# A change to a kernel

A Trainium2 kernel in Tile. Each change is traced through the code before it is run; then its result is given, and at the end why.

## The inputs

From the reference program:

~~~python
D_MODEL = 2048
BATCH = 1
SEQ = 1024
DEPTH = 1
PLE_DIM = 256
ATTN_WIDTH = D_MODEL // 2
POOL_WIDTH = D_MODEL - ATTN_WIDTH
HEAD_DIM = 64
N_HEADS = ATTN_WIDTH // HEAD_DIM
N_KV_HEADS = max(1, N_HEADS // 8)
KV_GROUP = N_HEADS // N_KV_HEADS
WINDOW = 128
BLOCK = WINDOW
POOL_WINDOWS = (2, 4, 8, 16)
N_POOL_GROUPS = len(POOL_WINDOWS)
POOL_GROUP_DIM = POOL_WIDTH // N_POOL_GROUPS
REL_BUCKETS = 32
REL_MAX_DIST = 128
LN_EPS = 1e-5
DEEPNORM_ALPHA = (2.0 * DEPTH) ** 0.25
DEEPNORM_BETA = (8.0 * DEPTH) ** -0.25
Q_COLS = N_HEADS * HEAD_DIM
KV_COLS = N_KV_HEADS * HEAD_DIM
SPLIT_SIZES = (Q_COLS, KV_COLS, KV_COLS, ATTN_WIDTH, POOL_WIDTH, POOL_WIDTH)
SPLIT_POINTS = tuple(int(c) for c in np.cumsum(SPLIT_SIZES)[:-1])
IN_COLS = int(sum(SPLIT_SIZES))
kernel_name = "hymba_swa_sink_pool_deepnorm"
_drawn_inputs = setup_inputs
def setup_inputs(seed: int = 0) -> dict:
    key = jax.random.key(seed)
    ks = jax.random.split(key, 14)
    f32 = jnp.float32
    x = jax.random.normal(ks[0], (BATCH, SEQ, D_MODEL), f32)
    p = jax.random.normal(ks[1], (DEPTH, BATCH, SEQ, PLE_DIM), f32)
    w_in = jax.random.normal(ks[2], (DEPTH, D_MODEL, IN_COLS), f32) * D_MODEL ** -0.5
    b_in = jax.random.normal(ks[3], (DEPTH, IN_COLS), f32) * 0.02
    w_out = jax.random.normal(ks[4], (DEPTH, D_MODEL, D_MODEL), f32) * (D_MODEL ** -0.5 * DEEPNORM_BETA)
    attn_sinks = jax.random.normal(ks[5], (DEPTH, N_HEADS), f32) * 0.5
    rel_bias = jax.random.normal(ks[6], (REL_BUCKETS, N_HEADS), f32) * 0.1
    w_pool = jax.random.normal(ks[7], (DEPTH, N_POOL_GROUPS, POOL_GROUP_DIM, POOL_GROUP_DIM), f32) * POOL_GROUP_DIM ** -0.5
    pool_scale = 1.0 + 0.1 * jax.random.normal(ks[8], (DEPTH, POOL_WIDTH), f32)
    w_ple = jax.random.normal(ks[9], (DEPTH, PLE_DIM, D_MODEL), f32) * PLE_DIM ** -0.5
    w_gate_ple = jax.random.normal(ks[10], (DEPTH, D_MODEL, D_MODEL), f32) * D_MODEL ** -0.5
    ln_gain = 1.0 + 0.02 * jax.random.normal(ks[11], (DEPTH, D_MODEL), f32)
    ln_bias = 0.02 * jax.random.normal(ks[12], (DEPTH, D_MODEL), f32)
    return {"x": x, "p": p, "w_in": w_in, "b_in": b_in, "w_out": w_out,
            "attn_sinks": attn_sinks, "rel_bias": rel_bias, "w_pool": w_pool,
            "pool_scale": pool_scale, "w_ple": w_ple, "w_gate_ple": w_gate_ple,
            "ln_gain": ln_gain, "ln_bias": ln_bias}
def setup_inputs(seed=0):
    import zlib
    import numpy as np
    out = dict(_drawn_inputs(seed))
    spreads = {}
    factors = {'b_in': 8.0,
     'attn_sinks': 61.315,
     'rel_bias': 26.333,
     'pool_scale': 3.58,
     'ln_gain': 8.44,
     'ln_bias': 8.442}
    for name, (base, spread) in spreads.items():
        noise = np.random.default_rng([zlib.crc32(name.encode()), seed]).standard_normal(out[name].shape)
        drawn = base * np.exp(spread * noise) if base else spread * noise
        out[name] = __import__('jax').numpy.asarray(drawn.astype(out[name].dtype))
    for name, factor in factors.items():
        out[name] = (out[name] * factor).astype(out[name].dtype)
    return out
~~~

## The kernel

This version passes the check below.

~~~python
from contextlib import ExitStack
import numpy as np
import concourse.bass as bass
import concourse.tile as tile
from concourse import mybir
from concourse.masks import make_identity
F32 = mybir.dt.float32
F32R = mybir.dt.float32r
AF = mybir.ActivationFunctionType
ALU = mybir.AluOpType
PSUM = bass.MemoryType.PSUM
P = 128
T = 512
D = 2048
NB = 16
ALPHA = 2.0 ** 0.25
EPS = 1e-5
NEG = -1e30
Q0, KB, VB, GA0, U0, GP0 = 0, 8, 9, 10, 18, 26
C_BIN, C_PS, C_G, C_B, C_SINK, C_HEAD, C_N = 0, 34, 42, 58, 74, 138, 202
class Layer:
    def __init__(self, ctx, tc, x, p, win, wgate, wout, wple, wpool, cst, rel, out):
        self.tc, self.nc = tc, tc.nc
        self.x, self.p, self.wple, self.wpool, self.rel, self.out = x, p, wple, wpool, rel, out
        pool = lambda n, b, **k: ctx.enter_context(tc.tile_pool(name=n, bufs=b, **k))
        self.fix = pool("fix", 1)
        self.wraw = pool("wraw", 4)
        self.wsp = pool("wsp", 3)
        self.slots = pool("slots", 42)
        self.sm = pool("sm", 4)
        self.ps = pool("ps", 1, space=PSUM)
        self.stream = []
        for h in range(2):
            src = []
            first = [KB, VB, Q0] if h == 0 else [KB, VB]
            src += [(win, b, k) for k in range(2) for b in first]
            for j in range(8):
                if j or len(first) == 2:
                    src += [(win, Q0 + j, k) for k in range(2)]
                src += [(wgate, 2 * j + i, k) for i in range(2) for k in range(2)]
            src += [(win, GA0 + j, k) for j in range(8) for k in range(2)]
            src += [(wout, j, 0) for j in range(NB)]
            src += [(win, U0 + j, k) for j in range(8) for k in range(2)]
            src += [(win, GP0 + j, k) for j in range(8) for k in range(2)]
            src += [(wout, j, 1) for j in range(NB)]
            self.stream += src
        self.keep = {len(self.stream) - NB + j: (self.fix, f"xh{j}", f"xl{j}") for j in range(8)}
        self.keep[2] = (self.fix, "ehi", "elo")
        self.stream += [(wout, j, 1) for j in range(8, NB)]
        self.raw, self.unit = {}, {}
        self.n_dma = self.n_split = self.n_used = 0
        self.clock = 0
        self.todo = {}
        self.n = 0
        nc = self.nc
        self.cst = self.fix.tile([P, C_N], F32, name="cst")
        self.cst_src = cst
        self.xt = {}
    def name(self, s):
        self.n += 1
        return f"{s}_{self.n}"
    def slot(self, dt=F32):
        return self.slots.tile([P, T + 16], dt, name=self.name("s"), tag="s")
    def small(self, w):
        return self.sm.tile([P, 16], F32, name=self.name("m"), tag="m")[:, :w]
    def bank(self, tag, bufs, shape=(P, T)):
        return self.ps.tile(list(shape), F32, name=self.name(tag), tag=tag, bufs=bufs)
    def c(self, i, n=1):
        return self.cst[:, i : i + n]
    def tt(self, out, a, b, op, eng=None):
        (eng or self.nc.vector).tensor_tensor(out=out, in0=a, in1=b, op=op)
    def ident_act(self, out, a, bias=0.0, scale=1.0):
        self.nc.scalar.activation(out, a, AF.Identity, bias=bias, scale=scale)
    def lo(self, out, a, hi, eng=None):
        self.tt(out, a, hi.bitcast(F32), ALU.subtract, eng)
    def after(self, n, fn):
        self.todo.setdefault(self.clock + n, []).append(fn)
    def tick(self):
        self.clock += 1
        for fn in self.todo.pop(self.clock, []):
            fn()
    def drain(self):
        while self.todo:
            self.tick()
    def load_to(self, n):
        while self.n_dma < min(n, len(self.stream)):
            w, b, k = self.stream[self.n_dma]
            r = self.wraw.tile([P, 1024], F32, name=self.name("raw"), tag="raw")
            self.nc.sync.dma_start(out=r, in_=w[b, k])
            self.raw[self.n_dma] = r
            self.n_dma += 1
    def split_to(self, n):
        while self.n_split < min(n, len(self.stream)):
            self.load_to(self.n_split + 1)
            r = self.raw.pop(self.n_split)
            self.unit[self.n_split] = self.split_unit(r, self.keep.get(self.n_split))
            self.n_split += 1
    def split_unit(self, r, place=None, parts=1):
        pool, *tags = place or (self.wsp, "whi", "wlo")
        hi, lo = (pool.tile([P, 1024], F32R, name=self.name(t), tag=t) for t in tags)
        n = 1024 // parts
        for i in range(parts):
            f = slice(i * n, i * n + n)
            self.nc.scalar.copy(out=hi[:, f], in_=r[:, f])
            self.lo(lo[:, f], r[:, f], hi[:, f])
        return hi, lo
    def next_unit(self):
        k = self.n_used
        self.n_used += 1
        self.split_to(k + 3)
        self.load_to(k + 5)
        return self.unit.pop(k)
    def mm3(self, ps, w, x, start, stop):
        (wh, wl), (xh, xl) = w, x
        mm = self.nc.tensor.matmul
        mm(ps, wh, xh, start=start, stop=False)
        mm(ps, wh, xl, start=False, stop=False)
        mm(ps, wl, xh, start=False, stop=stop)
    def project(self, xs, units=2, nblk=1):
        outs = [self.bank(*(("mm", 3) if i < 2 else ("pv", 1))) for i in range(nblk)]
        for u in range(units):
            ws = [self.next_unit() for _ in range(nblk)]
            for k in range(8):
                for o, (wh, wl) in zip(outs, ws):
                    s = slice(k * P, (k + 1) * P)
                    kt = u * 8 + k
                    self.mm3(o, (wh[:, s], wl[:, s]), xs[kt], kt == 0, kt == 8 * units - 1)
                if k * nblk // 4 != (k * nblk + nblk) // 4:
                    self.tick()
        return outs
    def load_x(self, h, u):
        r = self.wraw.tile([P, 2, T], F32, name=self.name("xraw"), tag="raw")
        self.nc.sync.dma_start(out=r, in_=self.x[h, u])
        return r
    def split_x(self, r, u):
        hi = self.fix.tile([P, 2, T], F32R, name=self.name("xh"), tag=f"xh{u}")
        lo = self.fix.tile([P, 2, T], F32R, name=self.name("xl"), tag=f"xl{u}")
        self.nc.scalar.copy(out=hi, in_=r)
        self.lo(lo, r, hi)
        for k in range(2):
            self.xt[2 * u + k] = (hi[:, k, :], lo[:, k, :])
    def split_slots(self, src, eng=None):
        hi, lo = self.slot(F32R), self.slot(F32R)
        self.nc.scalar.copy(out=hi[:, :T], in_=src)
        self.lo(lo[:, :T], src, hi[:, :T], eng)
        return hi[:, :T], lo[:, :T]
    def keys(self, h, kps, vps):
        nc = self.nc
        if h:
            for t in self.ks:
                nc.scalar.copy(out=t[:, 0:P], in_=t[:, T : T + P].bitcast(F32))
            nc.scalar.copy(out=self.vs[:, 0], in_=self.vs[:, 4].bitcast(F32))
        kf = self.slot()
        self.ident_act(kf[:, :T], kps, self.c(C_BIN + KB))
        for g in range(2):
            s = slice(64 * g, 64 * g + 64)
            kh, kl = self.ks[2 * g], self.ks[2 * g + 1]
            for d in range(2):
                o = slice(64 * d, 64 * d + 64)
                nc.scalar.copy(out=kh[o, P : P + T], in_=kf[s, :T])
            for d in range(2):
                o = slice(64 * d, 64 * d + 64)
                if o == s:
                    self.lo(kl[o, P : P + T], kf[s, :T], kh[s, P : P + T])
            o = slice(64 - 64 * g, 128 - 64 * g)
            self.lo(kl[o, P : P + T], kf[s, :T], kh[s, P : P + T])
        vf = self.slot()
        self.ident_act(vf[:, :T], vps, self.c(C_BIN + VB))
        def tv():
            ps = self.bank("tr", 2, (P, 4, 2, 64))
            for b in range(4):
                nc.tensor.transpose(ps[:, b].rearrange("p g d -> p (g d)"), vf[:, b * P : (b + 1) * P], self.ident)
            hi = self.vs[:, 1:5, :, 0:64]
            nc.scalar.copy(out=hi, in_=ps)
            self.lo(self.vs[:, 1:5, :, 64:128], ps, hi)
        self.after(1, tv)
    def heads(self, h, j, qps):
        nc, g = self.nc, j // 4
        rq = self.slot()
        self.ident_act(rq[:, :T], qps, self.b8[:, j : j + 1], 0.125)
        qs = [self.slot(F32R), self.slot(F32R)]
        a, b = slice(0, 64), slice(64, 128)
        nc.scalar.copy(out=qs[0][a, :T], in_=rq[a, :T])
        self.lo(qs[0][b, :T], rq[a, :T], qs[0][a, :T])
        nc.scalar.copy(out=qs[1][b, :T], in_=rq[b, :T])
        self.lo(qs[1][a, :T], rq[b, :T], qs[1][b, :T])
        bias = self.slot()
        bias = bias[:, :T].rearrange("p (e k) -> p e k", e=2)
        nc.sync.dma_start(out=bias, in_=self.rel[j])
        kh, kl = self.ks[2 * g], self.ks[2 * g + 1]
        st = self.sm.tile([P, 64], F32, name=self.name("st"), tag="st", bufs=3)
        mx, neg, sk, den, rec = (st[:, 8 * i : 8 * i + 8] for i in range(5))
        sc = [self.slot() for _ in range(4)]
        sc = [s[:, :T].rearrange("p (e k) -> p e k", e=2) for s in sc]
        pt = {}
        pre = self.slot()
        pv = {}
        def k0(bq):
            return P if h == 0 and bq == 0 else 0
        def score(bq):
            ps = self.bank("sc", 2, (P, 2, 256))
            z = k0(bq)
            for e in range(2):
                q = qs[e][:, bq * P : (bq + 1) * P]
                for i, kk in enumerate((kh, kl)):
                    nc.tensor.matmul(ps[:, e, z:], q, kk[:, bq * P + z : bq * P + 256], start=i == 0, stop=i == 1)
            for e in range(2):
                nc.vector.tensor_tensor_reduce(
                    out=sc[bq][:, e, z:], in0=ps[:, e, z:], in1=bias[:, e, z:], op0=ALU.add, op1=ALU.max, scale=1.0,
                    scalar=self.c(C_SINK + 8 * j + 2 * bq + e), accum_out=mx[:, 2 * bq + e : 2 * bq + e + 1])
        def shift():
            nc.vector.tensor_scalar(out=neg, in0=mx, scalar1=-1.0, scalar2=None, op0=ALU.mult)
            self.tt(sk, self.c(C_SINK + 8 * j, 8), neg, ALU.add)
            nc.scalar.activation(sk, sk, AF.Exp)
        def softmax(bq):
            z, h2 = k0(bq), slice(2 * bq, 2 * bq + 2)
            for e in range(2):
                i = 2 * bq + e
                nc.scalar.activation(sc[bq][:, e, z:], sc[bq][:, e, z:], AF.Exp, bias=neg[:, i : i + 1],
                                     accum_out=den[:, i : i + 1])
            self.tt(den[:, h2], den[:, h2], sk[:, h2], ALU.add)
            nc.vector.reciprocal(out=rec[:, h2], in_=den[:, h2])
            old, cur = sc[bq][:, :, 0:P], sc[bq][:, :, P:]
            if z == 0:
                self.tt(cur, old, cur, ALU.add, nc.gpsimd)
            for e in range(2):
                i = 2 * bq + e
                nc.gpsimd.tensor_scalar(out=cur[:, e], in0=cur[:, e], scalar1=rec[:, i : i + 1],
                                        scalar2=1.0, op0=ALU.mult, op1=ALU.mult)
        def trans(bq):
            if bq % 2 == 0:
                pt[0] = self.bank("tr", 2)
            ps = pt[0]
            for e in range(2):
                o = (2 * (bq % 2) + e) * P
                nc.tensor.transpose(ps[:, o : o + P], sc[bq][:, e, P:], self.ident)
            if bq % 2 == 0:
                return
            hi, lo = self.slot(), self.slot()
            nc.scalar.copy(out=hi.bitcast(F32R)[:, :T], in_=ps)
            self.tt(lo[:, :T], ps, hi[:, :T], ALU.subtract)
            for i, a in enumerate((hi, lo)):
                for side in range(2):
                    o = self.slot(F32R)
                    a4, o4 = (t[:, :T].rearrange("p (c q) -> p c q", c=4) for t in (a, o))
                    sign = 1 if side else -1
                    nc.gpsimd.affine_select(out=o4, in_=a4, pattern=[[0, 4], [sign, P]], compare_op=ALU.is_ge, fill=0.0,
                                            base=0 if side else -1, channel_multiplier=-sign)
                    pt[bq // 2, side, i] = o
        def value(bq):
            if bq % 2 == 0:
                pv[0] = self.bank("pv", 1, (P, 2, 2, P))
            ps = pv[0]
            z = k0(bq) // P
            o = 256 * (bq % 2)
            ms = [(s, i) for s in range(z, 2) for i in range(2)]
            for s, i in ms:
                nc.tensor.matmul(ps[:, bq % 2], self.vs[:, bq + s, g, :], pt[bq // 2, s, i][:, o : o + 256],
                                 start=(s, i) == ms[0], stop=(s, i) == ms[-1])
            if bq % 2 == 1:
                low = self.slot()
                low = low[0:64, :T].rearrange("p (b e q) -> p b e q", b=2, e=2)
                nc.scalar.copy(out=low, in_=ps[64:128])
                f = slice((bq - 1) * P, (bq + 1) * P)
                for e in range(2):
                    o = pre[64 * e : 64 * e + 64, f].rearrange("p (b q) -> p b q", b=2)
                    self.tt(o, ps[0:64, :, e], low[:, :, e], ALU.add)
        for bq in range(4):
            self.after(2 + bq, lambda bq=bq: score(bq))
        self.after(5, shift)
        for bq in range(4):
            self.after(6 + bq // 2, lambda bq=bq: softmax(bq))
            self.after(8 + 2 * (bq // 2), lambda bq=bq: trans(bq))
            self.after(11 + bq, lambda bq=bq: value(bq))
        return pre[:, :T]
    def pool_u(self, h, j, ps):
        nc, g = self.nc, j // 2
        w = 2 << g
        u = self.slot()
        if h == 0:
            nc.gpsimd.memset(u[:, 0:16], 0.0)
        else:
            nc.gpsimd.tensor_copy(out=u[:, 0:16], in_=self.tail[:, j])
        self.ident_act(u[:, 16:], ps, self.c(C_BIN + U0 + j))
        if h == 0:
            nc.gpsimd.tensor_copy(out=self.tail[:, j], in_=u[:, T : T + 16])
        cur, d, first = u, 1, 1
        while d < w:
            nxt = self.slot()
            end = 2 * d == w
            f = 16 if end else first
            self.tt(nxt[:, f:], cur[:, f:], cur[:, f - d : T + 16 - d], ALU.add, nc.gpsimd)
            cur, d = nxt, 2 * d
            first = first + d
        if h == 0:
            self.tt(cur[:, 16 : 16 + 16], cur[:, 16 : 16 + 16], self.c(C_HEAD + 16 * g, 16), ALU.mult, nc.gpsimd)
        df = self.slot()
        nc.vector.scalar_tensor_tensor(out=df[:, :T], in0=cur[:, 16:], scalar=1.0 / w, in1=u[:, 16:],
                                       op0=ALU.mult, op1=ALU.subtract)
        return self.split_slots(df[:, :T])
    def mix(self, g, diffs, wp):
        pres = []
        wh, wl = wp
        for e in range(2):
            ps = self.bank("tr", 2)
            for k in range(2):
                w = tuple(t.rearrange("p (g k d) -> p g k d", g=2, k=2)[:, g % 2, k, e * P : (e + 1) * P] for t in (wh, wl))
                self.mm3(ps, w, diffs[k], k == 0, k == 1)
            o = self.slot()
            self.ident_act(o[:, :T], ps, 0.0, self.c(C_PS + 2 * g + e))
            pres.append(o[:, :T])
        return pres
    def extra(self, src):
        r = self.wraw.tile([P, 1024], F32, name=self.name("raw"), tag="raw")
        self.nc.sync.dma_start(out=r, in_=src)
        hi = self.fix.tile([P, 1024], F32R, name=self.name("ehi"), tag="ehi")
        lo = self.fix.tile([P, 1024], F32R, name=self.name("elo"), tag="elo")
        self.nc.scalar.copy(out=hi, in_=r)
        self.lo(lo, r, hi)
        return hi, lo
    def gated(self, pre, ps, col, parts=1):
        sg, hi, lo = self.slot(), self.slot(F32R), self.slot(F32R)
        n = T // parts
        for i in range(parts):
            f = slice(i * n, i * n + n)
            self.nc.scalar.activation(sg[:, f], ps[:, f], AF.Silu, bias=self.c(C_BIN + col))
            self.tt(sg[:, f], sg[:, f], pre[:, f], ALU.mult, self.nc.gpsimd if parts == 1 else None)
            self.nc.scalar.copy(out=hi[:, f], in_=sg[:, f])
            self.lo(lo[:, f], sg[:, f], hi[:, f])
        return hi[:, :T], lo[:, :T]
    def embed(self, xs, j, wp, pp):
        nc = self.nc
        ps, = self.project(xs)
        pl = self.bank("sc", 2)
        for k in range(2):
            self.mm3(pl, tuple(t[:, j % 4, k] for t in wp), pp[k], k == 0, k == 1)
        sg, xx = self.slot()[:, :T], self.slot()[:, :T]
        self.tt(xx, xs[j][0].bitcast(F32), xs[j][1].bitcast(F32), ALU.add, nc.gpsimd)
        nc.scalar.activation(sg, ps, AF.Sigmoid)
        self.tt(sg, sg, pl, ALU.mult)
        nc.vector.scalar_tensor_tensor(out=xx, in0=xx, scalar=ALPHA, in1=sg, op0=ALU.mult, op1=ALU.add)
        return xx
    def norm_begin(self, cols, r, order):
        f = cols
        self.ln = dict(n=f.stop - f.start, f=f, d={}, first=[], s=None, todo=[r[j][:, f] for j in order])
    def norm_lower(self, upto, eng):
        L = self.ln
        for d in L["todo"][L["done"] : upto]:
            self.tt(d, d, L["s"], ALU.subtract, eng)
        L["done"] = max(upto, L["done"])
    def norm_add(self, r, j, ps, last=False):
        L, n, nc = self.ln, self.ln["n"], self.nc
        d = r[j][:, L["f"]]
        self.tt(d, d, ps, ALU.add)
        L["d"][j] = d
        if L["s"] is None:
            L["first"].append(d)
            k = len(L["first"])
            if k == 2:
                L["sum"] = self.slot()[:, :n]
                self.tt(L["sum"], L["first"][0], d, ALU.add, nc.gpsimd)
            elif 2 < k <= 4:
                self.tt(L["sum"], L["sum"], d, ALU.add, nc.gpsimd)
            return
        self.norm_lower(len(L["d"]) + 2, nc.gpsimd)
        self.tt(L["sum"], L["sum"], d, ALU.add)
        self.norm_square(d, nc.vector if last else nc.gpsimd)
    def norm_square(self, d, eng):
        L, n = self.ln, self.ln["n"]
        q = self.slot()[:, :n]
        self.nc.scalar.activation(q, d, AF.Square)
        if "sq" not in L:
            L["sq"] = q
        else:
            self.tt(L["sq"], L["sq"], q, ALU.add, eng)
    def norm_shift(self):
        nc, L, n = self.nc, self.ln, self.ln["n"]
        ps = self.bank("sc", 2)[:, :n]
        nc.tensor.matmul(ps, self.ones4, L["sum"], start=True, stop=True)
        sh = self.slot()[:, :n]
        nc.scalar.copy(out=sh, in_=ps)
        L["s"] = sh
        nc.vector.scalar_tensor_tensor(out=L["sum"], in0=sh, scalar=-4.0, in1=L["sum"], op0=ALU.mult, op1=ALU.add)
        k = L["done"] = len(L["first"])
        self.norm_lower(k + 2, nc.vector)
        for i, d in enumerate(L["first"]):
            self.tt(d, d, sh, ALU.subtract)
            if i >= 4:
                self.tt(L["sum"], L["sum"], d, ALU.add)
            self.norm_square(d, nc.gpsimd)
    def norm_stats(self, L):
        nc, n = self.nc, L["n"] // P
        ps = self.bank("sc", 2, (P, 8))
        for i, a in enumerate((L["sum"], L["sq"])):
            for b in range(n):
                nc.tensor.matmul(ps[:, 4 * i + b : 4 * i + b + 1], a[:, b * P : (b + 1) * P], self.onecol,
                                 start=True, stop=True)
        st = self.sm.tile([P, 64], F32, name=self.name("st"), tag="st", bufs=3)
        mu, eq, msq, var, rstd, nmr = (st[:, 4 * i : 4 * i + n] for i in range(6))
        nc.vector.tensor_copy(out=mu, in_=ps[:, 0:n])
        self.tt(msq, mu, mu, ALU.mult)
        nc.vector.tensor_copy(out=eq, in_=ps[:, 4 : 4 + n])
        nc.vector.scalar_tensor_tensor(out=var, in0=eq, scalar=EPS, in1=msq, op0=ALU.add, op1=ALU.subtract)
        self.tt(rstd, var, self.mhalf[:, :n], ALU.pow, nc.gpsimd)
        nc.vector.scalar_tensor_tensor(out=nmr, in0=mu, scalar=-1.0, in1=rstd, op0=ALU.mult, op1=ALU.mult)
        for i, a in enumerate((rstd, nmr)):
            dg = self.slot()[:, : n * P].rearrange("p (b t) -> p b t", b=n)
            for b in range(n):
                if i == 0:
                    nc.vector.tensor_scalar(out=dg[:, b], in0=self.ident, scalar1=a[:, b : b + 1], scalar2=None, op0=ALU.mult)
                else:
                    nc.scalar.activation(dg[:, b], self.ident, AF.Copy, scale=a[:, b : b + 1])
            ps = self.bank("sc", 2)[:, : n * P]
            nc.tensor.matmul(ps, self.ones, dg.rearrange("p b t -> p (b t)"), start=True, stop=True)
            L["ab"[i]] = ps
    def norm_evac(self, L, which="ab"):
        for i in which:
            o = self.slot()[:, : L["n"]]
            self.nc.scalar.copy(out=o, in_=L[i])
            L[i] = o
    def norm_out(self, L, h, j, eng):
        nc, n = self.nc, L["n"]
        d = L["d"].pop(j)
        self.tt(d, d, L["a"], ALU.mult)
        self.tt(d, d, L["b"], ALU.add, eng)
        self.ident_act(d, d, self.c(C_B + j), self.c(C_G + j))
        (nc.sync if h else nc.scalar).dma_start(out=self.out[h, j, :, L["f"]], in_=d)
    def run(self):
        nc, tc = self.nc, self.tc
        fix = self.fix
        warm = fix.tile([P, 256], F32R, name="warm", tag="xl7")
        nc.vector.memset(warm.bitcast(F32), 0.0)
        wps = self.bank("tr", 2)[:, :256]
        for i in range(14):
            nc.tensor.matmul(wps, warm[:, :P], warm, start=True, stop=True)
        head = [self.wraw.tile([P, 1024], F32, name=self.name("raw"), tag="raw") for _ in range(2)]
        x0 = self.wraw.tile([P, 2, T], F32, name=self.name("xraw"), tag="raw")
        ld = nc.sync.dma_start
        for c in range(2):
            s = slice(512 * c, 512 * c + 512)
            for i in range(2):
                w, b, k = self.stream[i]
                ld(out=head[i][:, s], in_=w[b, k][:, s])
                if i == 0:
                    ld(out=x0[:, c], in_=self.x[0, 0, :, c])
        w, b, k = self.stream[2]
        xh = fix.tile([P, 2, T], F32R, name=self.name("xh"), tag="xh0")
        xl = fix.tile([P, 2, T], F32R, name=self.name("xl"), tag="xl0")
        self.n_dma = self.n_split = 2
        self.unit[0] = tuple(self.wsp.tile([P, 1024], F32R, name=self.name(t), tag=t) for t in ("whi", "wlo"))
        self.unit[1] = tuple(self.wsp.tile([P, 1024], F32R, name=self.name(t), tag=t) for t in ("whi", "wlo"))
        for c in range(2):
            f = slice(512 * c, 512 * c + 512)
            for i in range(2):
                hi, lo = self.unit[i]
                nc.scalar.copy(out=hi[:, f], in_=head[i][:, f])
                if i == 0:
                    nc.vector.tensor_copy(out=xh[:, c], in_=x0[:, c])
                    self.lo(xl[:, c], x0[:, c], xh[:, c])
                self.lo(lo[:, f], head[i][:, f], hi[:, f])
        for k in range(2):
            self.xt[k] = (xh[:, k, :], xl[:, k, :])
        self.split_to(3)
        nc.sync.dma_start(out=self.cst, in_=self.cst_src)
        for u in range(1, 8):
            self.split_x(self.load_x(0, u), u)
        self.ident = fix.tile([P, P], F32, name="ident")
        make_identity(nc, self.ident)
        self.ones4 = fix.tile([P, P], F32, name="ones4")
        nc.gpsimd.memset(self.ones4, 1.0 / 512)
        self.ones = fix.tile([P, P], F32, name="ones")
        nc.gpsimd.memset(self.ones, 1.0)
        self.onecol = fix.tile([P, 1], F32, name="onecol")
        nc.gpsimd.memset(self.onecol, 1.0 / D)
        self.mhalf = fix.tile([P, 4], F32, name="mhalf")
        nc.gpsimd.memset(self.mhalf, -0.5)
        self.b8 = fix.tile([P, 8], F32, name="b8")
        nc.gpsimd.tensor_scalar(out=self.b8, in0=self.c(C_BIN, 8), scalar1=0.125, scalar2=1.0, op0=ALU.mult, op1=ALU.mult)
        self.ks = [fix.tile([P, T + P], F32R, name=f"ks{i}") for i in range(4)]
        self.vs = fix.tile([P, 5, 2, P], F32R, name="vs")
        self.tail = fix.tile([P, 8, 16], F32, name="tail")
        for h in range(2):
            self.half(h)
        self.drain()
    def half(self, h):
        nc = self.nc
        xs = [self.xt[k] for k in range(NB)]
        kps, vps, *qps = self.project(xs, nblk=2 if h else 3)
        self.keys(h, kps, vps)
        pr = self.wraw.tile([P, 2, T], F32, name=self.name("praw"), tag="raw")
        nc.sync.dma_start(out=pr, in_=self.p[h])
        pp = [self.split_slots(pr[:, k, :]) for k in range(2)]
        pa, r = [], []
        for j in range(8):
            pa.append(self.heads(h, j, (qps or self.project(xs)).pop()))
            if j % 2 == 0:
                wp = [t.rearrange("p (b k m) -> p b k m", b=4, k=2) for t in self.extra(self.wple[j // 2])]
            for i in range(2 * j, 2 * j + 2):
                r.append(self.embed(xs, i, wp, pp))
        cc = []
        for j in range(8):
            ps, = self.project(xs)
            cc.append(self.gated(pa[j], ps, GA0 + j, 1 + j // 7))
        for j in range(NB):
            ps, = self.project(cc, units=1)
            self.tt(r[j], r[j], ps, ALU.add)
        pm, dl = [], []
        for j in range(8):
            if j % 4 == 0:
                wp = self.extra(self.wpool[j // 4])
            ps, = self.project(xs)
            dl.append(self.pool_u(h, j, ps))
            if j % 2:
                self.after(7, lambda g=j // 2, d=tuple(dl[-2:]), wp=wp: pm.extend(self.mix(g, d, wp)))
        cc = []
        while len(pm) < 0:
            self.tick()
        for j in range(8):
            ps, = self.project(xs)
            cc.append(self.gated(pm[j], ps, GP0 + j, 1 + j // 7))
        order = list(range(NB))
        if h == 0:
            self.norm_begin(slice(0, T), r, order)
            for i, j in enumerate(order):
                if j % 2 == 0:
                    self.split_x(self.load_x(1, j // 2), j // 2)
                ps, = self.project(cc, units=1)
                self.norm_add(r, j, ps)
                if i == 3:
                    self.after(2, self.norm_shift)
            L = self.ln
            self.after(4, lambda: self.norm_stats(L))
            self.after(5, lambda: self.norm_evac(L))
            for j in range(NB):
                self.after(6 + j // 2, lambda j=j: self.norm_out(L, 0, j, nc.gpsimd if j % 2 else nc.vector))
            return
        kept = {}
        for half in range(2):
            f = slice(256 * half, 256 * half + 256)
            if half:
                order = [j + 8 * k for j in range(8) for k in range(2)]
            self.norm_begin(f, r, order)
            for i, j in enumerate(order):
                w = kept[j] if half and j < 8 else self.next_unit()
                if not half and j < 8:
                    kept[j] = w
                ps = self.bank(*(("mm", 3) if i % 5 < 3 else ("tr", 2)))[:, :256]
                for k in range(8):
                    s = slice(k * P, (k + 1) * P)
                    self.mm3(ps, (w[0][:, s], w[1][:, s]), tuple(c[:, f] for c in cc[k]), k == 0, k == 7)
                self.norm_add(r, j, ps, last=half and i >= 14)
                if i == 3:
                    self.after(2, self.norm_shift)
                self.tick()
            L = self.ln
            if half == 0:
                self.after(3, lambda L=L: self.norm_stats(L))
                self.after(4, lambda L=L: self.norm_evac(L))
                for j in range(NB):
                    self.after(5 + j // 2, lambda j=j, L=L: self.norm_out(L, 1, j, nc.gpsimd if j % 3 else nc.vector))
            else:
                self.drain()
                self.norm_stats(L)
                self.norm_evac(L, "b")
                for j in range(NB):
                    self.norm_out(L, 1, j, nc.gpsimd if j % 3 else nc.vector)
def _bucket(d):
    large = 16 + (np.log(np.float32(max(d, 1)) / np.float32(16)) / np.float32(np.log(8.0)) * np.float32(16)).astype(np.int32)
    return d if d < 16 else min(int(large), 31)
def _blocks(w):
    return np.ascontiguousarray(w.reshape(2, 8, P, -1, P).transpose(3, 0, 2, 1, 4)).reshape(-1, 2, P, 1024)
def _layout(x, p, w_in, b_in, w_out, attn_sinks, rel_bias, w_pool, pool_scale, w_ple, w_gate_ple, ln_gain, ln_bias):
    a = {}
    a["x"] = x[0].reshape(2, T, 8, 2, P).transpose(0, 2, 4, 3, 1)
    a["p"] = p[0, 0].reshape(2, T, 2, P).transpose(0, 3, 2, 1)
    a["win"] = _blocks(w_in[0])
    a["wgate"] = _blocks(w_gate_ple[0])
    a["wout"] = _blocks(w_out[0])
    a["wple"] = w_ple[0].reshape(2, P, 4, 4, P).transpose(2, 1, 3, 0, 4).reshape(4, P, 1024)
    a["wpool"] = w_pool[0].reshape(2, 2, 2, P, 256).transpose(0, 3, 1, 2, 4).reshape(2, P, 1024)
    head = np.ones((4, 16), np.float32)
    for g in range(4):
        w = 2 << g
        head[g, : w - 1] = [w / (t + 1) for t in range(w - 1)]
    sinks = np.broadcast_to(attn_sinks[0].reshape(8, 1, 2), (8, 4, 2)).reshape(1, 64)
    a["cst"] = np.concatenate([
        b_in[0].reshape(-1, P).T, pool_scale[0].reshape(-1, P).T, ln_gain[0].reshape(-1, P).T,
        ln_bias[0].reshape(-1, P).T, np.broadcast_to(sinks, (P, 64)), np.broadcast_to(head.reshape(1, 64), (P, 64))], axis=1)
    row = np.full((16, 383), NEG, np.float32)
    row[:, 128:256] = rel_bias[[_bucket(d) for d in range(127, -1, -1)]].T
    rel = np.stack([row[:, 127 - q : 383 - q] for q in range(P)])
    a["rel"] = rel.reshape(P, 8, 2, 256).transpose(1, 0, 2, 3)
    return {k: np.ascontiguousarray(v) for k, v in a.items()}
def build(nc, tc, a, out):
    with ExitStack() as ctx:
        Layer(ctx, tc, a["x"], a["p"], a["win"], a["wgate"], a["wout"], a["wple"], a["wpool"], a["cst"], a["rel"], out).run()
def kernel(**inputs):
    import concourse.bacc as _bacc
    from concourse.bass_utils import run_bass_kernel_spmd as _run
    arrays = _layout(**{k: np.asarray(v) for k, v in inputs.items()})
    nc = _bacc.Bacc("TRN2", target_bir_lowering=False, num_devices=1, dynamic_dma_scratch_size=1024)
    a = {k: nc.dram_tensor(f"in_{k}", v.shape, F32, kind="ExternalInput").ap() for k, v in arrays.items()}
    out = nc.dram_tensor("out_0", (2, NB, P, T), F32, kind="ExternalOutput").ap()
    with tile.TileContext(nc) as tc:
        build(nc, tc, a, out)
    r = _run(nc, [{f"in_{k}": v for k, v in arrays.items()}], core_ids=[0])
    o = r.results[0]["out_0"]
    return np.ascontiguousarray(o.transpose(0, 3, 1, 2)).reshape(1, 1024, D)
~~~

## The check

Each version is built for the chip and then run in the instruction-level simulator with its race detector on. The run must end, and the outputs must be finite and agree with the reference within bounds. A version can fail by a data race, a semaphore race, a deadlock, NaN or inf, wrong values, a read of memory that it has not written, or a refusal by the build. The simulator fills memory that was never written with NaN and refuses most reads of bytes that still belong to an earlier tile. Tile gives a tile its slot at its first write; tiles of one tag take their slots in the order in which the code first writes them, while other ready work may be reordered; a deadlock over slots is found when the kernel is built.

## Change 1, to the kernel above

~~~diff
--- before.py
+++ after.py
@@ -25,19 +25,19 @@
         pool = lambda n, b, **k: ctx.enter_context(tc.tile_pool(name=n, bufs=b, **k))
         self.fix = pool("fix", 1)
         self.wraw = pool("wraw", 4)
-        self.wsp = pool("wsp", 3)
-        self.slots = pool("slots", 42)
+        self.wsp = pool("wsp", 4)
+        self.slots = pool("slots", 38)
         self.sm = pool("sm", 4)
         self.ps = pool("ps", 1, space=PSUM)
         self.stream = []
         for h in range(2):
             src = []
-            first = [KB, VB, Q0] if h == 0 else [KB, VB]
-            src += [(win, b, k) for k in range(2) for b in first]
+            first = [(win, KB), (win, VB)] + ([] if h else [(win, Q0), (wgate, 0)])
+            src += [(w, b, k) for k in range(2) for w, b in first]
             for j in range(8):
-                if j or len(first) == 2:
+                if j or h:
                     src += [(win, Q0 + j, k) for k in range(2)]
-                src += [(wgate, 2 * j + i, k) for i in range(2) for k in range(2)]
+                src += [(wgate, 2 * j + i, k) for i in range(2) for k in range(2) if h or j or i]
             src += [(win, GA0 + j, k) for j in range(8) for k in range(2)]
             src += [(wout, j, 0) for j in range(NB)]
             src += [(win, U0 + j, k) for j in range(8) for k in range(2)]
@@ -117,7 +117,7 @@
         mm(ps, wh, xl, start=False, stop=False)
         mm(ps, wl, xh, start=False, stop=stop)
     def project(self, xs, units=2, nblk=1):
-        outs = [self.bank(*(("mm", 3) if i < 2 else ("pv", 1))) for i in range(nblk)]
+        outs = [self.bank(*(("mm", 3) if i < 2 else ("pv", 1) if i == 2 else ("tr", 2))) for i in range(nblk)]
         for u in range(units):
             ws = [self.next_unit() for _ in range(nblk)]
             for k in range(8):
@@ -265,13 +265,14 @@
                 for e in range(2):
                     o = pre[64 * e : 64 * e + 64, f].rearrange("p (b q) -> p b q", b=2)
                     self.tt(o, ps[0:64, :, e], low[:, :, e], ALU.add)
+        t = 1 if h == 0 and j == 0 else 0
         for bq in range(4):
-            self.after(2 + bq, lambda bq=bq: score(bq))
-        self.after(5, shift)
+            self.after(t + 2 + bq, lambda bq=bq: score(bq))
+        self.after(t + 5, shift)
         for bq in range(4):
-            self.after(6 + bq // 2, lambda bq=bq: softmax(bq))
-            self.after(8 + 2 * (bq // 2), lambda bq=bq: trans(bq))
-            self.after(11 + bq, lambda bq=bq: value(bq))
+            self.after(t + 6 + bq // 2, lambda bq=bq: softmax(bq))
+            self.after(t + 8 + 2 * (bq // 2), lambda bq=bq: trans(bq))
+            self.after(t + 11 + bq, lambda bq=bq: value(bq))
         return pre[:, :T]
     def pool_u(self, h, j, ps):
         nc, g = self.nc, j // 2
@@ -328,9 +329,8 @@
             self.nc.scalar.copy(out=hi[:, f], in_=sg[:, f])
             self.lo(lo[:, f], sg[:, f], hi[:, f])
         return hi[:, :T], lo[:, :T]
-    def embed(self, xs, j, wp, pp):
+    def embed(self, xs, j, ps, wp, pp):
         nc = self.nc
-        ps, = self.project(xs)
         pl = self.bank("sc", 2)
         for k in range(2):
             self.mm3(pl, tuple(t[:, j % 4, k] for t in wp), pp[k], k == 0, k == 1)
@@ -376,7 +376,9 @@
     def norm_shift(self):
         nc, L, n = self.nc, self.ln, self.ln["n"]
         ps = self.bank("sc", 2)[:, :n]
-        nc.tensor.matmul(ps, self.ones4, L["sum"], start=True, stop=True)
+        m4 = self.slot(F32R)[:, :n]
+        nc.scalar.copy(out=m4, in_=L["sum"])
+        nc.tensor.matmul(ps, self.ones4, m4, start=True, stop=True)
         sh = self.slot()[:, :n]
         nc.scalar.copy(out=sh, in_=ps)
         L["s"] = sh
@@ -388,43 +390,62 @@
             if i >= 4:
                 self.tt(L["sum"], L["sum"], d, ALU.add)
             self.norm_square(d, nc.gpsimd)
-    def norm_stats(self, L):
-        nc, n = self.nc, L["n"] // P
-        ps = self.bank("sc", 2, (P, 8))
+    def norm_mean(self, L):
+        nc, n = self.nc, L["n"]
+        L["m"] = self.bank("sc", 2)[:, :n]
+        nc.tensor.matmul(L["m"], self.mean, L["sum"], start=True, stop=True)
+        n //= P
+        ps = self.bank("pv", 1, (P, 8))
         for i, a in enumerate((L["sum"], L["sq"])):
             for b in range(n):
-                nc.tensor.matmul(ps[:, 4 * i + b : 4 * i + b + 1], a[:, b * P : (b + 1) * P], self.onecol,
+                nc.tensor.matmul(ps[:, n * i + b : n * i + b + 1], a[:, b * P : (b + 1) * P], self.mean[:, 0:1],
                                  start=True, stop=True)
+        self.norm_evac(L, "m", "ms")
         st = self.sm.tile([P, 64], F32, name=self.name("st"), tag="st", bufs=3)
-        mu, eq, msq, var, rstd, nmr = (st[:, 4 * i : 4 * i + n] for i in range(6))
-        nc.vector.tensor_copy(out=mu, in_=ps[:, 0:n])
-        self.tt(msq, mu, mu, ALU.mult)
-        nc.vector.tensor_copy(out=eq, in_=ps[:, 4 : 4 + n])
-        nc.vector.scalar_tensor_tensor(out=var, in0=eq, scalar=EPS, in1=msq, op0=ALU.add, op1=ALU.subtract)
-        self.tt(rstd, var, self.mhalf[:, :n], ALU.pow, nc.gpsimd)
-        nc.vector.scalar_tensor_tensor(out=nmr, in0=mu, scalar=-1.0, in1=rstd, op0=ALU.mult, op1=ALU.mult)
-        for i, a in enumerate((rstd, nmr)):
-            dg = self.slot()[:, : n * P].rearrange("p (b t) -> p b t", b=n)
-            for b in range(n):
-                if i == 0:
-                    nc.vector.tensor_scalar(out=dg[:, b], in0=self.ident, scalar1=a[:, b : b + 1], scalar2=None, op0=ALU.mult)
-                else:
-                    nc.scalar.activation(dg[:, b], self.ident, AF.Copy, scale=a[:, b : b + 1])
-            ps = self.bank("sc", 2)[:, : n * P]
-            nc.tensor.matmul(ps, self.ones, dg.rearrange("p b t -> p (b t)"), start=True, stop=True)
-            L["ab"[i]] = ps
-    def norm_evac(self, L, which="ab"):
-        for i in which:
-            o = self.slot()[:, : L["n"]]
-            self.nc.scalar.copy(out=o, in_=L[i])
-            L[i] = o
-    def norm_out(self, L, h, j, eng):
+        mom, msq, var, L["rstd"] = st[:, : 2 * n], st[:, 8 : 8 + n], st[:, 16 : 16 + n], st[:, 24 : 24 + n]
+        nc.vector.tensor_copy(out=mom, in_=ps[:, : 2 * n])
+        self.tt(msq, mom[:, :n], mom[:, :n], ALU.mult)
+        nc.vector.scalar_tensor_tensor(out=var, in0=mom[:, n:], scalar=EPS, in1=msq, op0=ALU.add, op1=ALU.subtract)
+        self.tt(L["rstd"], var, self.mhalf[:, :n], ALU.pow, nc.gpsimd)
+    def norm_scale(self, L):
+        nc, n = self.nc, L["n"] // P
+        dg = self.slot()[:, : n * P].rearrange("p (b t) -> p b t", b=n)
+        for b in range(n):
+            if b % 2:
+                nc.scalar.activation(dg[:, b], self.ident, AF.Copy, scale=L["rstd"][:, b : b + 1])
+            else:
+                nc.vector.tensor_scalar(out=dg[:, b], in0=self.ident, scalar1=L["rstd"][:, b : b + 1], scalar2=None,
+                                        op0=ALU.mult)
+        L["a"] = self.bank("sc", 2)[:, : L["n"]]
+        nc.tensor.matmul(L["a"], self.ones, dg.rearrange("p b t -> p (b t)"), start=True, stop=True)
+    def norm_evac(self, L, k, to):
+        L[to] = self.slot()[:, : L["n"]]
+        self.nc.scalar.copy(out=L[to], in_=L[k])
+    def norm_center(self, L, j, pool):
+        d = L["d"][j]
+        self.tt(d, d, L["ms" if pool else "m"], ALU.subtract, self.nc.gpsimd if pool else None)
+    def norm_out(self, L, h, j, act=True):
         nc, n = self.nc, L["n"]
         d = L["d"].pop(j)
         self.tt(d, d, L["a"], ALU.mult)
-        self.tt(d, d, L["b"], ALU.add, eng)
-        self.ident_act(d, d, self.c(C_B + j), self.c(C_G + j))
-        (nc.sync if h else nc.scalar).dma_start(out=self.out[h, j, :, L["f"]], in_=d)
+        k = T // n
+        if j % k == 0:
+            L["y"] = self.slot()[:, :T].rearrange("p (k n) -> p k n", k=k) if k > 1 else d.rearrange("p (k n) -> p k n", k=1)
+        y = L["y"][:, j % k]
+        if act:
+            self.ident_act(y, d, self.c(C_B + j), self.c(C_G + j))
+        else:
+            nc.vector.tensor_scalar(out=y, in0=d, scalar1=self.c(C_G + j), scalar2=self.c(C_B + j), op0=ALU.mult, op1=ALU.add)
+        if j % k == k - 1:
+            o = self.out[h, j - k + 1 : j + 1, :, L["f"]].rearrange("k p n -> p k n")
+            (nc.sync if h else nc.scalar).dma_start(out=o, in_=L["y"])
+    def norm_later(self, L, h, t):
+        self.after(t, lambda: self.norm_mean(L))
+        self.after(t + 1, lambda: self.norm_scale(L))
+        self.after(t + 2, lambda: self.norm_evac(L, "a", "a"))
+        for j in range(NB):
+            self.after(t + 1 + j // 2, lambda j=j: self.norm_center(L, j, True))
+            self.after(t + 3 + j // 2, lambda j=j: self.norm_out(L, h, j))
     def run(self):
         nc, tc = self.nc, self.tc
         fix = self.fix
@@ -433,45 +454,49 @@
         wps = self.bank("tr", 2)[:, :256]
         for i in range(14):
             nc.tensor.matmul(wps, warm[:, :P], warm, start=True, stop=True)
-        head = [self.wraw.tile([P, 1024], F32, name=self.name("raw"), tag="raw") for _ in range(2)]
-        x0 = self.wraw.tile([P, 2, T], F32, name=self.name("xraw"), tag="raw")
-        ld = nc.sync.dma_start
-        for c in range(2):
-            s = slice(512 * c, 512 * c + 512)
-            for i in range(2):
-                w, b, k = self.stream[i]
-                ld(out=head[i][:, s], in_=w[b, k][:, s])
-                if i == 0:
-                    ld(out=x0[:, c], in_=self.x[0, 0, :, c])
-        w, b, k = self.stream[2]
-        xh = fix.tile([P, 2, T], F32R, name=self.name("xh"), tag="xh0")
-        xl = fix.tile([P, 2, T], F32R, name=self.name("xl"), tag="xl0")
-        self.n_dma = self.n_split = 2
-        self.unit[0] = tuple(self.wsp.tile([P, 1024], F32R, name=self.name(t), tag=t) for t in ("whi", "wlo"))
-        self.unit[1] = tuple(self.wsp.tile([P, 1024], F32R, name=self.name(t), tag=t) for t in ("whi", "wlo"))
-        for c in range(2):
-            f = slice(512 * c, 512 * c + 512)
-            for i in range(2):
-                hi, lo = self.unit[i]
-                nc.scalar.copy(out=hi[:, f], in_=head[i][:, f])
-                if i == 0:
-                    nc.vector.tensor_copy(out=xh[:, c], in_=x0[:, c])
-                    self.lo(xl[:, c], x0[:, c], xh[:, c])
-                self.lo(lo[:, f], head[i][:, f], hi[:, f])
-        for k in range(2):
-            self.xt[k] = (xh[:, k, :], xl[:, k, :])
-        self.split_to(3)
+        raws = [self.wraw.tile([P, 1024], F32, name=self.name("raw"), tag="raw") for _ in range(4)]
+        for i in range(4):
+            pool, *tags = self.keep.get(i) or (self.wsp, "whi", "wlo")
+            self.unit[i] = tuple(pool.tile([P, 1024], F32R, name=self.name(t), tag=t) for t in tags)
+        self.n_dma = self.n_split = 4
+        for c in range(4):
+            x2 = [self.slot()[:, :T] for _ in range(2)]
+            f = slice(256 * c, 256 * c + 256)
+            order = ["x0", 0, 1, "x1", 2, 3] if c == 0 else ["x0", "x1", 0, 1, 2, 3]
+            for o in order:
+                if isinstance(o, int):
+                    w, b, k = self.stream[o]
+                    nc.sync.dma_start(out=raws[o][:, f], in_=w[b, k][:, f])
+                else:
+                    k = int(o[1])
+                    nc.sync.dma_start(out=x2[k], in_=self.x[0, c, :, k])
+            xh, xl = (fix.tile([P, 2, T], F32R, name=self.name(t), tag=f"{t}{c}") for t in ("xh", "xl"))
+            for o in order:
+                if isinstance(o, int):
+                    hi, lo = self.unit[o]
+                    nc.scalar.copy(out=hi[:, f], in_=raws[o][:, f])
+                    self.lo(lo[:, f], raws[o][:, f], hi[:, f])
+                else:
+                    k = int(o[1])
+                    if c == 0:
+                        nc.vector.tensor_copy(out=xh[:, k], in_=x2[k])
+                    else:
+                        nc.scalar.copy(out=xh[:, k], in_=x2[k])
+                    self.lo(xl[:, k], x2[k], xh[:, k])
+                    self.xt[2 * c + k] = (xh[:, k, :], xl[:, k, :])
+        self.split_x(self.load_x(0, 4), 4)
+        self.split_to(5)
         nc.sync.dma_start(out=self.cst, in_=self.cst_src)
-        for u in range(1, 8):
+        for u in range(5, 8):
             self.split_x(self.load_x(0, u), u)
         self.ident = fix.tile([P, P], F32, name="ident")
         make_identity(nc, self.ident)
-        self.ones4 = fix.tile([P, P], F32, name="ones4")
-        nc.gpsimd.memset(self.ones4, 1.0 / 512)
+        self.ones4 = fix.tile([P, P], F32R, name="ones4")
+        nc.gpsimd.memset(self.ones4.bitcast(F32), 1.0 / 512)
         self.ones = fix.tile([P, P], F32, name="ones")
         nc.gpsimd.memset(self.ones, 1.0)
-        self.onecol = fix.tile([P, 1], F32, name="onecol")
-        nc.gpsimd.memset(self.onecol, 1.0 / D)
+        self.mean = fix.tile([P, P], F32, name="mean")
+        nc.gpsimd.memset(self.mean, 1.0 / D)
         self.mhalf = fix.tile([P, 4], F32, name="mhalf")
         nc.gpsimd.memset(self.mhalf, -0.5)
         self.b8 = fix.tile([P, 8], F32, name="b8")
@@ -485,18 +510,19 @@
     def half(self, h):
         nc = self.nc
         xs = [self.xt[k] for k in range(NB)]
-        kps, vps, *qps = self.project(xs, nblk=2 if h else 3)
+        kps, vps, *early = self.project(xs, nblk=2 if h else 4)
         self.keys(h, kps, vps)
         pr = self.wraw.tile([P, 2, T], F32, name=self.name("praw"), tag="raw")
         nc.sync.dma_start(out=pr, in_=self.p[h])
         pp = [self.split_slots(pr[:, k, :]) for k in range(2)]
         pa, r = [], []
         for j in range(8):
-            pa.append(self.heads(h, j, (qps or self.project(xs)).pop()))
+            pa.append(self.heads(h, j, (early or self.project(xs)).pop(0)))
             if j % 2 == 0:
                 wp = [t.rearrange("p (b k m) -> p b k m", b=4, k=2) for t in self.extra(self.wple[j // 2])]
             for i in range(2 * j, 2 * j + 2):
-                r.append(self.embed(xs, i, wp, pp))
+                ps = (early or self.project(xs)).pop(0)
+                r.append(self.embed(xs, i, ps, wp, pp))
         cc = []
         for j in range(8):
             ps, = self.project(xs)
@@ -528,11 +554,7 @@
                 self.norm_add(r, j, ps)
                 if i == 3:
                     self.after(2, self.norm_shift)
-            L = self.ln
-            self.after(4, lambda: self.norm_stats(L))
-            self.after(5, lambda: self.norm_evac(L))
-            for j in range(NB):
-                self.after(6 + j // 2, lambda j=j: self.norm_out(L, 0, j, nc.gpsimd if j % 2 else nc.vector))
+            self.norm_later(self.ln, h, 4)
             return
         kept = {}
         for half in range(2):
@@ -540,30 +562,41 @@
             if half:
                 order = [j + 8 * k for j in range(8) for k in range(2)]
             self.norm_begin(f, r, order)
+            ws, ps = {}, {}
             for i, j in enumerate(order):
                 w = kept[j] if half and j < 8 else self.next_unit()
                 if not half and j < 8:
                     kept[j] = w
-                ps = self.bank(*(("mm", 3) if i % 5 < 3 else ("tr", 2)))[:, :256]
-                for k in range(8):
-                    s = slice(k * P, (k + 1) * P)
-                    self.mm3(ps, (w[0][:, s], w[1][:, s]), tuple(c[:, f] for c in cc[k]), k == 0, k == 7)
-                self.norm_add(r, j, ps, last=half and i >= 14)
+                ws[j] = w
+                ps[j] = self.bank(*(("mm", 3) if i % 5 < 3 else ("tr", 2)))[:, :256]
+                todo = [(j, range(8))]
+                if not half and i < 3:
+                    todo = [(j, range(7))] + [(jj, [7]) for jj in order[: 3 * (i // 2)]]
+                for jj, ks in todo:
+                    for k in ks:
+                        s = slice(k * P, (k + 1) * P)
+                        self.mm3(ps[jj], tuple(t[:, s] for t in ws[jj]), tuple(c[:, f] for c in cc[k]), k == 0, k == 7)
+                if not half and i < 3:
+                    for jj in order[: 3 * (i // 2)]:
+                        self.norm_add(r, jj, ps[jj])
+                    self.tick()
+                    continue
+                ps = {j: ps[j]}
+                self.norm_add(r, j, ps[j], last=half and i >= 14)
                 if i == 3:
                     self.after(2, self.norm_shift)
                 self.tick()
             L = self.ln
             if half == 0:
-                self.after(3, lambda L=L: self.norm_stats(L))
-                self.after(4, lambda L=L: self.norm_evac(L))
-                for j in range(NB):
-                    self.after(5 + j // 2, lambda j=j, L=L: self.norm_out(L, 1, j, nc.gpsimd if j % 3 else nc.vector))
+                self.norm_later(L, h, 3)
             else:
                 self.drain()
-                self.norm_stats(L)
-                self.norm_evac(L, "b")
+                self.norm_mean(L)
                 for j in range(NB):
-                    self.norm_out(L, 1, j, nc.gpsimd if j % 3 else nc.vector)
+                    self.norm_center(L, j, j >= 8)
+                self.norm_scale(L)
+                for j in range(NB):
+                    self.norm_out(L, h, j, j % 5 != 4)
 def _bucket(d):
     large = 16 + (np.log(np.float32(max(d, 1)) / np.float32(16)) / np.float32(np.log(8.0)) * np.float32(16)).astype(np.int32)
     return d if d < 16 else min(int(large), 31)
~~~

### Trace

1. The hunks in the diff's order:
- Pools: `wsp` 3 to 4, `slots` 42 to 38. The stream gives half 0 a first group of four blocks, with `(wgate, 0)` moved up.
- `project`: a fourth output goes to tag `tr`.
- `heads`: ticks are shifted by `t` for the first head.
- `embed`: takes `ps` as an argument.
- `norm_shift`: adds an F32R copy `m4` as moving operand.
- `norm_stats` is replaced by `norm_mean`, `norm_scale`, `norm_center`, a new `norm_evac(L, k, to)`, a new `norm_out` with `L["y"]`, and `norm_later`.
- `run`: new head loads, `ones4` in F32R, and `mean` [128,128] in place of `onecol`.
- `half`: `early` list, first three columns of the last output deferred at k=7, new tail.

2. SBUF space. `fix` holds 16 x tiles of 4096 (65536), `ehi`/`elo` 8192, `ks` 10240, `vs` 5120, `tail` 512, four [128,128] squares 2048, `cst` 808 (832 padded), and `b8` and `mhalf` 64: 92544. `wraw` is 16384, `wsp` 4*2*4096 = 32768, `slots` 38*2112 = 80256, `st` 768. The total is 222720. With 224 KiB less the 1024 scratch, about 228,200 remains, so about 5,500 bytes are free. The earlier sum was about 222496. Space closes.

3. PSUM: `mm` 3, `pv` 1, `tr` 2, `sc` 2 makes 8 banks, unchanged. The four-block project takes mm, mm, pv, tr. The gate block sits in one `tr` bank until `embed(0)`, and `tv` at the first later tick takes the other. The `pv` bank holding Q is read by `ident_act` in `heads` before any `value`. No conflict.

4. Do stream and consumption agree? Half 0 begins KB, VB, Q0, gate0 at k=0, then the same at k=1. For j=0, the Q entries are skipped (`if j or h`) and i=0 is filtered, leaving gate1 for both k. `early` is [Q, gate0]: `heads` pops index 0, then `embed` 0 pops gate0, and `embed` 1 projects gate1. In half 1 `early` is empty, and Q0 is in the stream. They agree.

5. Is there a cycle over `wsp`? Unit 2 goes to `ehi`/`elo`; units 0, 1, 3, 4 fill the four slots. `next_unit` for k=3 also splits unit 5, which waits for unit 0's matmuls. Those need units 0 to 3 and x0, x1 pieces, all split earlier on ScalarE and VectorE. In the second round units 4 to 7 need four slots, released by 0, 1, 3 and 4's predecessors; 8 and 9 wait on 4 and 5. No operand of a waiting matmul lies behind the blocked copy. It closes.

6. Startup loads: c runs 0..3, each with two slots `x2`, x tiles `xh{c}`/`xl{c}` and a 256-column piece of four raws. The pieces cover 1024 columns; `xt[0..7]` is set. Then u=4, and 5..7 later. All 16 entries are written. `xl7` follows `warm`, a release by the warm matmuls.

7. `norm_shift`: `m4` is written before its matmul; `ones4` and `m4` are both F32R; 1/512 is exact. `sum` is corrected with the same `sh` that is subtracted from the data, so rounding of the shift cancels. Values hold.

8. Deferred columns, half 0 of the last output: i=0 and i=1 run k 0..6; i=2 runs k 0..6, then k=7 for `order[:3]`. Three `mm` banks are open with one group each, stop comes at k=7, and `norm_add` follows for 0, 1, 2. At i=3 `ps[j]` is bound anew in the dict. It closes.

9. `norm_mean`: `L["m"]` is [128,n] from `mean`, in `sc`. The moment columns `n * i + b` are 0..7 for n=4 and 0..3 for n=2, and `mom` reads exactly 2n. GpSimd gets `ms` in SBUF, never `m` in PSUM, which the Trainium skill's PSUM page forbids to GpSimd. `self.norm_evac(L, "m", "ms")` sets key `ms`, then copies from key `m`: two distinct tiles. That use is right.

10. `norm_later` has another use: `self.after(t + 2, lambda: self.norm_evac(L, "a", "a"))`. Does the source survive? The body is `L[to] = self.slot()[:, : L["n"]]` and then `self.nc.scalar.copy(out=L[to], in_=L[k])`. With k = to = "a", the first line replaces the PSUM view set by `norm_scale` with a fresh slot. The second evaluates `L["a"]` for both operands, so the copy reads the new slot and writes it. The old code kept the new tile in `o`, copied from `L[i]`, and only then rebound the key.

11. Does anything write that slot first? `self.slot()` makes a new named tile, and no line touches it between creation and the copy. Its bytes belong to whichever earlier `s` tile last had the buffer, or are unwritten. The rstd broadcast in PSUM is never read on this path. `norm_out` then multiplies every `d` by this slot. The path runs for half 0 (`norm_later(self.ln, h, 4)`, fired while half 1 projects) and again for the first columns of half 1. Only the final tail skips the evacuation.

12. Slots with 38: in the final half `r` 16 and `cc` 16 make 32; `ms`, `a`, `sum`, `sh`, `sq`, `q` bring 38. The next `y` waits for `q`, freed by an add already issued. At head 7, about 36 are live at the first `trans`. The peaks are tight, but no printed cycle appears. `L["y"]` for n=256 fills both parts before its DMA; for n=512 it is `d` itself.

13. Ranking: the read in step 10 is certain on every schedule and is met at the first half's norm, before any output is complete. A slot deadlock from step 12 is only a small possibility, and NaN or wrong numbers would be a later form of the same fault. The forecast is a refused read of a tile that nobody has written.

Verdict before the run: it reads memory that it has not written, or goes out of bounds (chance of passing: 3 in 100).

### Result

The version read memory that it had not written, or went out of bounds.

~~~text
RuntimeError: Attempt to read data for sbuf tensor s_1026_6211 (id: 867) accessed memory that's potentially conflicting with
  - s_823_4937 (line 63, 
~~~

## Trying a fix

Step 10 found it: `norm_evac(L, "a", "a")` rebinds the key before reading it. `s_1026_6211` is likely that unwritten slot and `s_823_4937` an earlier tile on its bytes; the message is cut after line 63. The source must be read before the key is rebound.

~~~diff
--- before.py
+++ after.py
@@ -420,6 +420,7 @@
         nc.tensor.matmul(L["a"], self.ones, dg.rearrange("p b t -> p (b t)"), start=True, stop=True)
     def norm_evac(self, L, k, to):
-        L[to] = self.slot()[:, : L["n"]]
-        self.nc.scalar.copy(out=L[to], in_=L[k])
+        o = self.slot()[:, : L["n"]]
+        self.nc.scalar.copy(out=o, in_=L[k])
+        L[to] = o
     def norm_center(self, L, j, pool):
         d = L["d"][j]
~~~

The copy now reads the PSUM broadcast made by `norm_scale`, and `norm_out` then finds the SBUF copy under `a`. The call from `m` to `ms` keeps its meaning. Slot and bank counts stay as they were. The copy now holds the `sc` bank for one tick, with the other buffer free. Behind the first fault a race or wrong values in the new tail could still show, but the tail's arithmetic recounts correctly. Chance of passing: 88 in 100.

The patched version passed the check.

The run confirms that reading the key before rebinding it removes the refused read, and the check passes; the patched version was not run on a chip. The patch cures the fault and gives up no part of the change. The copy now waits for the broadcast matmul, an order that the data need. A separate target key would also do, but `norm_out` would then have to choose it, since the last tail reads `a` in PSUM.

## Why change 1 failed

The deciding rule is in the code: Python rebinds the key before the source is looked up, so with equal keys source and target are one tile. The passing kernel was protected by its order: it made `o`, copied from `L[i]` and only then stored `L[i] = o`. The refusal of another tile's bytes is the checker's rule. A chip would be harmed too, since by the code every `norm_out` on that path multiplies by leftover bytes (not run).

The trace in hindsight. Step 10 decided it, with step 11 showing that no write precedes the read. Step 5 is false in part, on the `wsp` slots: "units 0, 1, 3, 4 fill the four slots" holds, but "units 4 to 7 need four slots, released by 0, 1, 3 and 4's predecessors" does not. Unit 4 already holds the fourth slot, and units 5, 6 and 7 take those of 0, 1 and 3. Its "8 and 9 wait on 4 and 5" is right. The patched version keeps 38 slots and four `wsp` buffers and passes, which settles the doubt over a slot cycle in steps 5 and 12. Step 12's live counts were estimates, not a full trace.

To carry over. When a helper reads one dictionary key and stores a new tile under another, check that the source is looked up before the key is rebound, or else that no call passes equal keys.
